# A change to a kernel

A Trainium2 kernel in raw Bass. Each change is traced through the code before it is run; then its result is given, and at the end why.

## The inputs

From the reference program:

~~~python
D_MODEL = 1024
BATCH = 1
SEQ = 2048
DEPTH = 1
GRID_W = 64
CTX_LEN = 256
DN_HEADS = 4
DN_HEAD_DIM = 128
DN_WIDTH = DN_HEADS * DN_HEAD_DIM
DN_CHUNK = 64
DN_CONV_W = 3
HY_WIDTH = 256
HY_BANDS = 16
HY_EMB = 1 + 2 * HY_BANDS
HY_ORDER = 64
HY_CONV_W = 3
HY_TARGET = 1e-2
HY_FAST = 0.3
HY_SLOW = 1.5
SC_WIDTH = 256
SC_CONV_W = 3
N_BRANCH = 3
A_COLS = 4 * DN_WIDTH + 4 * DN_HEADS
B_OFF = A_COLS
C_OFF = B_OFF + 3 * HY_WIDTH
G_OFF = C_OFF + 3 * SC_WIDTH
N_IN = G_OFF + N_BRANCH * D_MODEL
N_EXPERTS = 16
CAPACITY_FACTOR = 2
EXPERT_FF = 768
NORM_EPS = 1e-6
kernel_name = "hybrid_deltanet_hyena_shortconv_ecmoe_diffusion"
~~~

The reference program's inputs, by name, type and shape:

~~~text
x: float32 [1, 2048, 1024]
c: float32 [1, 1024]
ctx: float32 [1, 256, 1024]
c_ctx: float32 [1024]
ada_w: float32 [1, 1024, 6144]
ada_b: float32 [1, 6144]
norm1_g: float32 [1, 1024]
norm2_g: float32 [1, 1024]
w_in: float32 [1, 1024, 6672]
dn_conv_w: float32 [1, 3, 1536]
dn_a_log: float32 [1, 2, 4]
dn_dt_bias: float32 [1, 2, 4]
dn_norm_g: float32 [1, 128]
hy_conv_w: float32 [1, 3, 768]
hy_conv_b: float32 [1, 768]
hy_w1: float32 [1, 33, 64]
hy_b1: float32 [1, 64]
hy_w2: float32 [1, 64, 64]
hy_b2: float32 [1, 64]
hy_w3: float32 [1, 64, 512]
hy_freq: float32 [1, 64]
hy_d_bias: float32 [1, 256]
sc_conv_w: float32 [1, 3, 256]
w_branch_a: float32 [1, 512, 1024]
w_branch_b: float32 [1, 256, 1024]
w_branch_c: float32 [1, 256, 1024]
w_out: float32 [1, 1024, 1024]
router_w: float32 [1, 1024, 16]
exp_w_gate: float32 [1, 16, 1024, 768]
exp_w_up: float32 [1, 16, 1024, 768]
exp_w_down: float32 [1, 16, 768, 1024]
final_norm_g: float32 [1024]
~~~

## The kernel

This version passes the check below. Parts that the changes do not touch are left out, as marked.

~~~python
import math
from contextlib import ExitStack
import numpy as np
import concourse.bass as bass
from concourse import mybir
F32 = mybir.dt.float32
U32 = mybir.dt.uint32
ALU = mybir.AluOpType
ACT = mybir.ActivationFunctionType
AXX = mybir.AxisListType.X
ds = bass.ds
P = 128
D = 1024
KD = D // P
SEQ, CTX = 2048, 256
TOK = CTX + SEQ
TW = 512
NT = SEQ // TW
GRID_W = 64
HEADS, HD = 4, 128
DNW = HEADS * HD
A_COLS = 4 * DNW + 4 * HEADS
HW = 256
B_OFF = A_COLS
C_OFF = B_OFF + 3 * HW
G_OFF = C_OFF + 3 * HW
# ... lines 27 to 38 left out
R_HYW, R_HYB, R_SCW, R_HYD, R_DNW, R_MLP = 41, 59, 65, 71, 73, 109
N_ROWS = 112
# ... lines 41 to 44 left out
    ui, li, su, sl = r <= c, r >= c, r < c, r > c
# ... lines 46 to 95 left out
def build(nc, A, out, stop=99):
    scr = lambda name, shape: nc.dram_tensor(name, shape, F32).ap()
# ... lines 98 to 100 left out
    z_d, y_d = scr("z_d", (SEQ, HW)), scr("y_d", (SEQ, HW))
# ... lines 102 to 107 left out
    with ExitStack() as top:
        used = []
        def sem(name):
            used.append(nc.alloc_semaphore(name))
            return used[-1]
# ... lines 113 to 116 left out
        def sbt(stack, name, shape, dt=F32):
            return stack.enter_context(nc.sbuf_tensor(name, shape, dt))
        PS = [top.enter_context(nc.psum_tensor(f"bank{i}", [P, 512], F32)) for i in range(8)]
        settled = top.enter_context(nc.semaphore("settled"))
        def plainly(eng):
            eng.sem_inc(settled, 1)
        eye = sbt(top, "eye", [P, P])
        ones = sbt(top, "ones", [P, P])
        epst = sbt(top, "epst", [P, 1])
        cols = sbt(top, "cols", [P, N_ROWS])
# ... lines 127 to 129 left out
        PH = top.enter_context(ExitStack())
        hT = sbt(PH, "hT", [P, KD, SEQ])
        gst = top.enter_context(ExitStack())
        hTc = sbt(gst, "hTc", [P, KD, CTX])
        def h_of(k, off, n):
            return hTc[:, k, off:off + n] if off < CTX else hT[:, k, off - CTX:off - CTX + n]
# ... lines 136 to 163 left out
                def _(sp):
                    sp.dma_start(eye[:, :], A["t_eye"]).then_inc(rows_in, 16)
                    for b in range(4):
                        sp.dma_start(ada[:, b], A["ada_w"][0, :, b * 512:(b + 1) * 512].rearrange("(k p) c -> p k c", p=P)).then_inc(ada_in[b], 16)
                    sp.dma_start(cb[:, :, :], A["ctx"][0].rearrange("(j p) c -> p j c", p=P)).then_inc(x_in[0], 16)
                    for g in range(1, 5):
                        sp.wait_ge(ada_mm, g)
                        sp.dma_start(rows_of(g), A["x"][0, (g - 1) * TW:g * TW, :].rearrange("(j p) c -> p j c", p=P)).then_inc(x_in[g], 16)
# ... lines 172 to 431 left out
        toff = lambda n: 0 if n == 0 else CTX + (n - 1) * TW
# ... lines 433 to 439 left out
        with ExitStack() as st:
            TB, YB, SB, NTB = 3, 7, 4, 3
# ... lines 442 to 470 left out
            with nc.Block() as block:
# ... lines 472 to 568 left out
                def _(act):
# ... lines 570 to 602 left out
                    def to_nat(g):
                        r, w = turn_no[g], width(units[g][2])
                        act.wait_ge(tr_mm, r + 1)
                        if r >= NTB:
                            act.wait_ge(nat_st[r % NTB], nat_stored(r - NTB))
                        act.activation(nat[:, r % NTB, 0:w], PS[6 + r % 2][:, 0:w], ACT.Copy).then_inc(nat_ok, 1)
# ... lines 609 to 631 left out
                def _(dve):
# ... lines 633 to 655 left out
                    def normed(g):
                        q, w = norm_no[g], width(units[g][2])
                        scale = HD ** -0.5 if units[g][1] == 0 else 1.0
# ... lines 659 to 672 left out
                    def mod_out(b):
# ... lines 674 to 676 left out
                        dst = modb[:, b // 2, b % 2 * 512:(b % 2 + 1) * 512]
# ... lines 678 to 705 left out
                def _(sp):
                    sp.dma_start(wg[:, :, :], A["w_in"][0, :, 4 * DNW:A_COLS].rearrange("(k p) c -> p k c", p=P)).then_inc(gw_in, 16)
                    sp.dma_start(dtb[:, :], A["dn_dt_bias"].rearrange("a d h -> a (d h)").to_broadcast([P, 8])).then_inc(gw_in, 16)
                    sp.dma_start(alog[:, :], A["dn_a_log"].rearrange("a d h -> a (d h)").to_broadcast([P, 8])).then_inc(gw_in, 16)
                    sp.dma_start(tri[:, :, :], A["t_tri"]).then_inc(gw_in, 16)
# ... lines 711 to 781 left out
        with ExitStack() as st:
# ... lines 783 to 788 left out
            S, R, V, O = big("S", 2), big("R", 2), big("V", 2), big("O", 4)
# ... lines 790 to 801 left out
            def mixed(v, b, h, n, first):
                at = v[:, first, h, :]
                step = (1 - 2 * first) * HEADS * P + b
# ... lines 805 to 814 left out
            def turned(it, e, l, x):
                return it * (4 * (NL - 1)) + (e // 2 * (2 * (NL - 1)) + 2 * (l - 1) + x + 1)
# ... lines 817 to 828 left out
            with nc.Block() as block:
                @block.sync
                def _(sp):
# ... lines 832 to 842 left out
                    def step(it, w, inverse, more):
# ... lines 844 to 858 left out
                def _(pe):
# ... lines 860 to 925 left out
                    def step(it, w, inverse, more):
# ... lines 927 to 956 left out
                def _(act):
# ... lines 958 to 981 left out
                    def step(it, w, inverse, more):
# ... lines 983 to 986 left out
                def _(pool):
# ... lines 988 to 1012 left out
                    def step(it, w, inverse, more):
# ... lines 1014 to 1032 left out
                def _(dve):
# ... lines 1034 to 1047 left out
                    def base(it, e):
# ... lines 1049 to 1059 left out
                    def merges(it, e):
                        for l in range(NL):
# ... lines 1062 to 1066 left out
                            for x in halves:
                                dve.wait_ge(U_mm, merge(it, e, l, x))
                                t = mixed(T, b, 2 * x, 2, 0)
                                dve.tensor_tensor(t, t, PS[2 + x][:, 0:2 * P].rearrange("p (n t b) -> p n t b", t=2, b=b), ALU.subtract).then_inc(up_ok, 1)
# ... lines 1071 to 1074 left out
                    def step(it, w, inverse, more):
# ... lines 1076 to 1087 left out
                        if inverse:
                            base(it, nx)
                            attention(it, nx)
                        for e in es:
# ... lines 1092 to 1094 left out
                            dve.tensor_tensor(S[:, d], S[:, d], b4(5 + 2 * d), ALU.add).then_inc(s_ok, 1)
                            dve.wait_ge(o1_ok, item(it, e))
                            dve.tensor_tensor(O[:, e], O[:, e], b4(4 + 2 * d), ALU.add).then_inc(o_ok, 1)
                        if inverse:
                            merges(it, nx)
                    all_steps(dve, step)
        if stop == 5:
            return
        gst.close()
        recycle()
# ... lines 1105 to 1243 stand in the diff
        with ExitStack() as st:
            zb = sbt(st, "zb", [P, 2, HW])
            hb = sbt(st, "hb", [P, 2, 2 * HW])
            fw = sbt(st, "fw", [P, 2, NB, 2 * FK])
            az = sbt(st, "az", [2 * FK, 2, 3, NB, HW])
            b_in, b_free, a_mm, a_ev, a_st = [sem("b_in0"), sem("b_in1")], sem("b_free"), sem("a_mm"), sem("a_ev"), [sem("a_st0"), sem("a_st1")]
            NBLK = FN // NB
            LD = 16 * (2 * NB + 1)
            with nc.Block() as block:
                @block.sync
                def _(sp):
                    with sp.Fori(0, NBLK // 2) as i:
                        for b in range(2):
                            sp.wait_ge(b_free, i * 2 + b + 1)
                            for buf, src in ((zb, z_d), (hb, h_d)):
                                for n in range(NB):
                                    sp.dma_start(buf[n * FR:(n + 1) * FR, b], src.rearrange("(a n) c -> n a c", n=FN)[ds(i * 2 * NB + (b * NB + n), 1)]
                                                 .rearrange("n a c -> (n a) c")).then_inc(b_in[b], 16)
                            sp.dma_start(fw[:, b], A["t_fa"][:, ds(i * 2 + b, 1)].rearrange("p a n k -> p (a n) k")).then_inc(b_in[b], 16)
                @block.tensor
                def _(pe):
                    with pe.Fori(0, NBLK // 2) as i:
# ... lines 1266 to 1308 left out
        with ExitStack() as st:
# ... lines 1310 to 1316 left out
            with nc.Block() as block:
# ... lines 1318 to 1360 left out
                def _(act):
# ... lines 1362 to 1377 left out
                    dst = fb_d.rearrange("r n k c -> (r n) (k c)")
# ... lines 1379 to 1394 left out
                def _(pool):
                    def body(n, b, k):
                        for v in range(2):
                            pool.wait_ge(sp_pr, n * 4 + v * 2 + 5)
                            pool.tensor_tensor(yp[:, v, 0, :], yp[:, v, 0, :], yp[:, v, 1, :], ALU.add).then_inc(sp_y, 1)
                    blocks(pool, body)
        if stop == 9:
            return
        with ExitStack() as st:
# ... lines 1404 to 1408 left out
            with nc.Block() as block:
# ... lines 1410 to 1434 left out
                def _(dve):
# ... lines 1436 to 1441 left out
                    with dve.Fori(0, NBLK // 2) as i:
# ... lines 1443 to 1448 left out
                def _(act):
                    with act.Fori(0, NBLK // 2) as i:
                        for b in range(2):
                            act.wait_ge(d_ev, i * NB + b * (NB // 2) + NB // 2 + 4)
                            act.dma_start(y_d.rearrange("(a n) c -> a n c", n=FN)[:, ds(i * 2 * NB + b * NB, NB), :], ys[:, b]).then_inc(d_st[b], 16)
                    for b in range(2):
                        act.wait_ge(d_st[b], 16 * (NBLK // 2 + 1))
        if stop == 10:
# ... lines 1457 to 1462 stand in the diff
            yn, ty = sbt(st, "yn", [P, 2, 4, HW]), sbt(st, "ty", [P, 2, TW])
            o_in, o_free, sum_ok, osq_ok, oss_ok = [sem("o_in0"), sem("o_in1")], sem("o_free"), sem("sum_ok"), sem("osq_ok"), sem("oss_ok")
            oln, ort, on_ok, o_tr, ya_ok = sem("oln"), sem("ort"), sem("on_ok"), sem("o_tr"), sem("ya_ok")
            y_in, y_free, y_tr, y_ok1, y_ok2 = [sem("y_in0"), sem("y_in1")], sem("y_free"), sem("y_tr"), sem("y_ok1"), sem("y_ok2")
            with nc.Block() as block:
                @block.sync
                def _(sp):
                    with sp.Fori(0, 2) as i:
                        for b in range(2):
                            sp.wait_ge(y_free, i * 2 + b + 1)
                            sp.dma_start(yn[:, b], y_d[ds(i * 1024 + b * TW, TW), :].rearrange("(j p) c -> p j c", p=P)).then_inc(y_in[b], 16)
                    with sp.Fori(0, TILES // 2) as i:
                        for b in range(2):
                            sp.wait_ge(o_free, i * 2 + b + 1)
                            for buf, src, lead in ((ofb, o_d[0], CTX // P), (obb, o_d[1], CTX // P), (szb, sz_d, 0)):
                                sp.dma_start(buf[:, b], src[ds(i * 2 + (b + lead), 1)].rearrange("a p h t -> p (a h) t")).then_inc(o_in[b], 16)
                @block.gpsimd
                def _(pool):
                    with pool.Fori(0, 2) as i:
                        for b in range(2):
                            for h in range(2):
                                pool.wait_ge(y_ok1, i * 4 + b * 2 + h + 3)
                                plainly(pool)
                                v = x0T[:, h, ds(i * 1024 + b * TW, TW)]
                                pool.tensor_tensor(v, v, ty[:, h, :], ALU.mult).then_inc(y_ok2, 1)
                    with pool.Fori(0, TILES // 2) as i:
                        for b in range(2):
                            pool.wait_ge(o_in[b], i * 48 + 48)
                            pool.tensor_tensor(ofb[:, b], ofb[:, b], obb[:, b], ALU.add).then_inc(sum_ok, 1)
# ... lines 1492 to 1504 left out
                def _(dve):
# ... lines 1506 to 1508 left out
                    with dve.Fori(0, 2) as i:
                        for b in range(2):
                            for h in range(2):
                                dve.wait_ge(y_tr, i * 4 + b * 2 + h + 1)
                                dve.wait_ge(y_ok2, i * 4 + b * 2 + h + 1)
                                dve.scalar_tensor_tensor(ty[:, h, :], zT[:, h, ds(i * 1024 + b * TW, TW)], cols[:, R_HYD + h:R_HYD + h + 1],
                                                         PS[4 + h][:, :], ALU.mult, ALU.add).then_inc(y_ok1, 1)
                    with dve.Fori(0, TILES // 2) as i:
                        for b in range(2):
# ... lines 1518 to 1521 left out
                            dve.tensor_tensor(ofb[:, b], ofb[:, b], ss[:, b, :].unsqueeze(2).to_broadcast([P, HEADS, P]), ALU.mult).then_inc(on_ok, 1)
                            dve.wait_ge(o_tr, at)
                            dve.scalar_tensor_tensor(yaT[:, :, ds(i * 2 * P + b * P, P)], PS[b][:, :].rearrange("p (h t) -> p h t", t=P),
                                                     cols[:, R_NG:R_NG + 1], szb[:, b], ALU.mult, ALU.mult).then_inc(ya_ok, 1)
# ... lines 1526 to 1528 left out
                def _(pe):
                    pe.sem_inc(y_ok2, 2)
                    with pe.Fori(0, 2) as i:
                        for b in range(2):
                            pe.wait_ge(y_in[b], i * 16 + 16)
                            for h in range(2):
                                pe.wait_ge(y_ok1, i * 4 + b * 2 + h + 1)
                                for j in range(4):
                                    last = pe.transpose(PS[4 + h][:, j * P:(j + 1) * P], yn[:, b, j, h * P:(h + 1) * P], eye[:, :])
                                last.then_inc(y_tr, 1)
                            pe.wait_ge(y_tr, i * 4 + b * 2 + 2)
                            pe.sem_inc(y_free, 1)
                    with pe.Fori(0, TILES // 2) as i:
                        for b in range(2):
                            pe.wait_ge(on_ok, i * 2 + b + 1)
                            for h in range(HEADS):
                                last = pe.transpose(PS[b][:, h * P:(h + 1) * P], ofb[:, b, h, :], eye[:, :])
                            last.then_inc(o_tr, 1)
        if stop == 11:
# ... lines 1548 to 1554 stand in the diff
            raw_in, bw_in, mg_st = [sem("raw_in0"), sem("raw_in1")], [sem(f"bw_in{j}") for j in range(3)], [sem(f"mg_st{i}") for i in range(4)]
            p1_mm, p5_mm, c11_mm, u2_mm, c12_mm, u3_mm, c21_mm, o_mm = [sem(n) for n in ("p1_mm", "p5_mm", "c11_mm", "u2_mm", "c12_mm", "u3_mm", "c21_mm", "o_mm")]
            s1_ok, s2_ok, s3_ok, s4_ok = [sem(n) for n in ("s1_ok", "s2_ok", "s3_ok", "s4_ok")]
            t1_ok, t2_ok, t3_ok, t4_ok = [sem(n) for n in ("t1_ok", "t2_ok", "t3_ok", "t4_ok")]
            p1s_ok, p5s_ok, u2s_ok, c11_ok, c12_ok, c22_ok = [sem(n) for n in ("p1s_ok", "p5s_ok", "u2s_ok", "c11_ok", "c12_ok", "c22_ok")]
            sg_ok, pr_ok, add_ok = [[sem(f"{n}{i}") for i in range(4)] for n in ("sg_ok", "pr_ok", "add_ok")]
            quads = [(p, cp, j) for p in range(2) for cp in range(KD // 2) for j in range(3)]
            NQ = len(quads)
            QP = NQ // 2
            places = [(0, 0), (0, 1), (1, 1), (1, 0)]
            branch = [(yaT, 0, 4, "w_branch_a"), (x0T, 4, 2, "w_branch_b"), (ycT, 6, 2, "w_branch_c")]
            def w(q, r, c):
                return raw[:, q % 2, 4 * c:4 * c + 4, r * P:(r + 1) * P]
            def t(p, r, c):
                return hT[:, 4 * r:4 * r + 4, (2 * p + c) * TW:(2 * p + c + 1) * TW]
            X, Y, Z = [lambda q, b=b: PS[b + 3 * (q % 2)] for b in range(3)]
            O = lambda q, i: PS[6 + i % 2]
            sums = lambda q: sum(1 for v in quads[:q] if v[2] > 0)
            with nc.Block() as block:
                @block.sync
                def _(sp):
                    def load_raw(q):
                        _, cp, j = quads[q]
                        c0 = G_OFF + j * D + cp * 2 * P
                        sp.dma_start(raw[:, q % 2], A["w_in"][0, :, c0:c0 + 2 * P].rearrange("(k p) c -> p k c", p=P)).then_inc(raw_in[q % 2], 16)
# ... lines 1580 to 1602 left out
                def _(pe):
                    def product(bank, lhs, rhs, first):
                        for k in range(4):
                            mm = pe.matmul(bank[:, :], lhs[:, k, :], rhs[:, k, :], start=first and k == 0, stop=k == 3, skip_group_check=not first)
                        return mm
                    def branch_product(q, i):
                        p, cp, j = quads[q]
                        src, k0, nk, _ = branch[j]
# ... lines 1611 to 1615 left out
                        for k in range(nk):
                            mm = pe.matmul(O(q, i)[:, :], bw[:, k0 + k, r * P:(r + 1) * P], src[:, k, (2 * p + c) * TW:(2 * p + c + 1) * TW],
# ... lines 1618 to 1658 left out
                def _(act):
                    def kept(dst, bank, mm, ok, q):
                        act.wait_ge(mm, q + 1)
                        act.activation(dst[:, :], bank[:, :], ACT.Copy).then_inc(ok, 1)
# ... lines 1663 to 1683 left out
                def _(dve):
                    def gated(q, i):
                        dve.wait_ge(o_mm, 4 * q + i + 1)
                        dve.wait_ge(sg_ok[i], q + 1)
                        if quads[q][2] == 0:
                            if q >= 3:
                                dve.wait_ge(mg_st[i], 16 * (q // 3))
                            dst = mg[:, i, :]
                        else:
                            dst = sg[:, i, :]
                        dve.tensor_tensor(dst, sg[:, i, :], O(q, i)[:, :], ALU.mult).then_inc(pr_ok[i], 1)
                    def summed(q, i, bank, mm, other, other_ok, ok):
# ... lines 1696 to 1702 left out
                    def s1(q):
                        dve.wait_ge(raw_in[q % 2], 16 * (q // 2 + 1))
                        if q >= 1:
                            dve.wait_ge(p5_mm, q)
                        dve.tensor_tensor(S1[:, :, :], w(q, 1, 0), w(q, 1, 1), ALU.add).then_inc(s1_ok, 1)
                    def s2(q):
                        dve.wait_ge(s1_ok, q + 1)
                        if q >= 1:
                            dve.wait_ge(u2_mm, q)
                        dve.tensor_tensor(S2[:, :, :], S1[:, :, :], w(q, 0, 0), ALU.subtract).then_inc(s2_ok, 1)
                    def s3(q):
                        dve.wait_ge(s1_ok, q + 1)
                        dve.tensor_tensor(w(q, 1, 0), w(q, 0, 0), w(q, 1, 0), ALU.subtract).then_inc(s3_ok, 1)
                    def s4(q):
                        dve.wait_ge(s2_ok, q + 1)
                        if q >= 1:
                            dve.wait_ge(c12_mm, q)
                        dve.tensor_tensor(S4[:, :, :], w(q, 0, 1), S2[:, :, :], ALU.subtract).then_inc(s4_ok, 1)
                    def t1(p):
                        dve.wait_ge(p5_mm, QP * p)
                        dve.tensor_tensor(T1[:, :, :], t(p, 0, 1), t(p, 0, 0), ALU.subtract).then_inc(t1_ok, 1)
                    def t2(p):
                        dve.wait_ge(t1_ok, p + 1)
                        dve.wait_ge(u2_mm, QP * p)
                        dve.tensor_tensor(T2[:, :, :], t(p, 1, 1), T1[:, :, :], ALU.subtract).then_inc(t2_ok, 1)
                    def t3(p):
                        dve.wait_ge(t1_ok, p + 1)
                        dve.tensor_tensor(t(p, 0, 1), t(p, 1, 1), t(p, 0, 1), ALU.subtract).then_inc(t3_ok, 1)
                    def t4(p):
                        dve.wait_ge(t2_ok, p + 1)
                        dve.wait_ge(c21_mm, QP * p)
                        dve.tensor_tensor(T4[:, :, :], t(p, 1, 0), T2[:, :, :], ALU.subtract).then_inc(t4_ok, 1)
# ... lines 1735 to 1740 left out
                    for q in range(NQ + 1):
                        turn = q == QP - 1
# ... lines 1743 to 1774 left out
                def _(pool):
                    for q in range(NQ):
                        if quads[q][2] == 0:
                            continue
                        for i in range(4):
                            pool.wait_ge(pr_ok[i], q + 1)
                            pool.tensor_tensor(mg[:, i, :], mg[:, i, :], sg[:, i, :], ALU.add).then_inc(add_ok[i], 1)
# ... lines 1782 to 1791 left out
        with ExitStack() as st:
            XB, HB = 3, 3
# ... lines 1794 to 1797 left out
            s1 = sbt(st, "s1", [P, XB, 1])
# ... lines 1799 to 1803 left out
            with nc.Block() as block:
# ... lines 1805 to 1836 left out
                def _(pe):
# ... lines 1838 to 1842 left out
                    def turn(t):
                        pe.wait_ge(h2_ok, t + 1)
                        if t >= 1:
                            pe.wait_ge(h2_cp, t)
                        for k in range(KD):
                            last = pe.transpose(PS[4 + k // 4][:, k % 4 * P:(k % 4 + 1) * P], h2[:, t % HB, k * P:(k + 1) * P], eye[:, :])
                        last.then_inc(h2_tr, 1)
# ... lines 1850 to 2140 left out
                    def turn(i, b, at):
                        pe.wait_ge(xe_in[b], i * 32 + 32)
                        for k2 in range(KD // 2):
                            for k in (2 * k2, 2 * k2 + 1):
                                for j in range(2):
                                    last = pe.transpose(PS[k2][:, (k % 2 * 2 + j) * P:(k % 2 * 2 + j + 1) * P], xe[:, b, j, k * P:(k + 1) * P], eye[:, :])
                            last.then_inc(xe_tr, 1)
# ... lines 2148 to 2216 left out
                def _(sp):
                    for t in range(TILES):
                        sp.dma_start(x1b[:, t, :], x1_d[t * P:(t + 1) * P, :]).then_inc(n_in[t], 16)
                    for t in range(TILES):
                        sp.wait_ge(n_ok, t + 1)
                        sp.dma_start(out[0, t * P:(t + 1) * P, :], x1b[:, t, :]).then_inc(n_st, 16)
                    sp.wait_ge(n_st, 16 * TILES)
                @block.vector
                def _(dve):
                    for t in range(TILES):
                        dve.wait_ge(n_rt, t + 1)
                        dve.scalar_tensor_tensor(x1b[:, t, :], x1b[:, t, :], sf[:, t, :], fgb[:, :], ALU.mult, ALU.mult).then_inc(n_ok, 1)
# ... lines 2229 to 2254 left out
    A = {n: nc.dram_tensor(f"in_{n}", a.shape, F32, kind="ExternalInput").ap() for n, a in given.items()}
# ... lines 2256 to 2259 left out
~~~

## The check

Each version is built for the chip and then run in the instruction-level simulator with its race detector on. The run must end, and the outputs must be finite and agree with the reference within bounds. A version can fail by a data race, a semaphore race, a deadlock, NaN or inf, wrong values, a read of memory that it has not written, or a refusal by the build. The simulator fills memory that was never written with NaN and refuses most reads of bytes that still belong to an earlier tile.

## Change 1, to the kernel above

~~~diff
--- before.py
+++ after.py
@@ -1105,139 +1105,284 @@
         yst = top.enter_context(ExitStack())
         x0T = sbt(yst, "x0T", [P, 2, SEQ])
         ycT = sbt(yst, "ycT", [P, 2, SEQ])
-        yaT = sbt(yst, "yaT", [P, HEADS, SEQ])
-        zT = yaT[:, 0:2, :]
+        zT = sbt(yst, "zT", [P, 2, SEQ])
         with ExitStack() as st:
-            wh = sbt(st, "wh", [P, 6, KD, P])
-            x1s, cs = sbt(st, "x1s", [P, SEQ]), sbt(st, "cs", [P, SEQ])
-            tmp, tm2 = sbt(st, "tmp_h", [P, 2, TW]), sbt(st, "tm2", [P, TW])
-            nat = sbt(st, "nat_h", [P, 2, TW])
-            NH2 = 24
-            w_ok, w_free = [sem(f"wh_ok{k}") for k in range(6)], sem("wh_free")
-            mm_ok, ps_free, c1, c2, c3 = sem("mm_ok_h"), sem("ps_free_h"), sem("c1_h"), sem("c2_h"), sem("c3_h")
-            z_ok, z_tr, znat_ok, z_st, ch_ok, yc_ok, zc_ok = sem("z_ok"), sem("z_tr"), sem("znat_ok"), [sem("z_st0"), sem("z_st1")], sem("ch_ok"), sem("yc_ok"), sem("zc_ok")
-            kinds = [(kind, n) for kind in range(6) for n in range(NT)]
+            raw, S1, S2, S4 = sbt(st, "raw_h", [P, 2, KD, 2 * P]), *[sbt(st, n, [P, 4, P]) for n in ("S1_h", "S2_h", "S4_h")]
+            T1, T2, T3, T4 = [sbt(st, n, [P, 4, TW]) for n in ("T1_h", "T2_h", "T3_h", "T4_h")]
+            p1s, p5s, u2s = [sbt(st, n, [P, TW]) for n in ("p1s_h", "p5s_h", "u2s_h")]
+            cb, cs = sbt(st, "cb_h", [P, 3, TW]), sbt(st, "cs", [P, 4, TW])
+            tmp, tm2, nat = [sbt(st, n, [P, 2, TW]) for n in ("tmp_h", "tm2", "nat_h")]
+            raw_in, z_st = [sem("raw_in0_h"), sem("raw_in1_h")], [sem("z_st0"), sem("z_st1")]
+            p1_mm, p5_mm, c11_mm, u2_mm, c12_mm, u3_mm, c21_mm = [sem(n + "_h") for n in ("p1_mm", "p5_mm", "c11_mm", "u2_mm", "c12_mm", "u3_mm", "c21_mm")]
+            s1_ok, s2_ok, s3_ok, s4_ok, t1_ok, t2_ok, t3_ok, t4_ok = [sem(n + "_h") for n in ("s1_ok", "s2_ok", "s3_ok", "s4_ok", "t1_ok", "t2_ok", "t3_ok", "t4_ok")]
+            p1s_ok, p5s_ok, u2s_ok, c11_ok, c12_ok, c22_ok, x_free = [sem(n + "_h") for n in ("p1s_ok", "p5s_ok", "u2s_ok", "c11_ok", "c12_ok", "c22_ok", "x_free")]
+            prod_ok, mid_ok, tap_ok, post_ok, z_tr, znat_ok = [sem(n + "_h") for n in ("prod_ok", "mid_ok", "tap_ok", "post_ok", "z_tr", "znat_ok")]
+            quads = [(p, kind) for p in range(2) for kind in range(6)]
+            NQ, QP = 12, 6
+            places = [(0, 0), (0, 1), (1, 1), (1, 0)]
+            conv_kinds = (0, 1, 2, 5)
+            convs = lambda q, i: sum(4 for v in quads[:q] if v[1] in conv_kinds) + i + 1
+            prods = lambda q, i: 4 * quads[q][0] + i + 1
+            turned = lambda p, i: 4 * p + i + 1
+            def w(q, r, c):
+                return raw[:, q % 2, 4 * c:4 * c + 4, r * P:(r + 1) * P]
+            def t(p, r, c):
+                return hT[:, 4 * r:4 * r + 4, (2 * p + c) * TW:(2 * p + c + 1) * TW]
+            X, Y, Z = lambda q: PS[q % 2], PS[2], PS[3]
+            def at(v, q, i):
+                h, c = places[i]
+                return v[:, h, (2 * quads[q][0] + c) * TW:(2 * quads[q][0] + c + 1) * TW]
+            def summand(q, i):
+                kind = quads[q][1]
+                if kind == 3:
+                    return at(ycT, q, i)
+                if kind == 4:
+                    return cs[:, i, :]
+                return X(q)[:, :] if i == 3 else cb[:, i, :]
             with nc.Block() as block:
                 @block.sync
                 def _(sp):
-                    with sp.Fori(0, 2) as h:
-                        for kind in range(6):
-                            sp.wait_ge(w_free, h * 6 + kind + 1)
-                            sp.dma_start(wh[:, kind, :, :], A["w_in"][0, :, ds(h * P + (B_OFF + kind * HW), P)]
-                                         .rearrange("(k p) c -> p k c", p=P)).then_inc(w_ok[kind], 16)
+                    def load_raw(q):
+                        c0 = B_OFF + quads[q][1] * HW
+                        sp.dma_start(raw[:, q % 2], A["w_in"][0, :, c0:c0 + HW].rearrange("(k p) c -> p k c", p=P)).then_inc(raw_in[q % 2], 16)
+                    load_raw(0)
+                    load_raw(1)
+                    for q in range(1, NQ + 1):
+                        p, kind = quads[q - 1]
+                        if q + 1 < NQ:
+                            sp.wait_ge(c21_mm, q)
+                            load_raw(q + 1)
+                        if kind == 3:
+                            for i, (h, c) in enumerate(places):
+                                sp.wait_ge(znat_ok, turned(p, i))
+                                sp.dma_start(z_d[(2 * p + c) * TW:(2 * p + c + 1) * TW, h * P:(h + 1) * P].rearrange("(j p) c -> p j c", p=P),
+                                             nat[:, i % 2, :].rearrange("p (j c) -> p j c", c=P)).then_inc(z_st[i % 2], 16)
+                    for b in range(2):
+                        sp.wait_ge(z_st[b], 64)
                 @block.tensor
                 def _(pe):
-                    def turn(h, n):
-                        pe.wait_ge(z_ok, h * NT + n + 1)
-                        pe.wait_ge(znat_ok, h * NT + n + 1)
+                    def product(bank, lhs, rhs, first):
+                        for k in range(4):
+                            mm = pe.matmul(bank[:, :], lhs[:, k, :], rhs[:, k, :], start=first and k == 0, stop=k == 3, skip_group_check=not first)
+                        return mm
+                    def turn(q, i):
+                        p = quads[q][0]
+                        pe.wait_ge(post_ok, convs(q - 1, i))
+                        if turned(p, i) > 2:
+                            pe.wait_ge(znat_ok, turned(p, i) - 2)
                         for j in range(4):
-                            last = pe.transpose(PS[4 + n % 2][:, j * P:(j + 1) * P], tmp[:, n % 2, j * P:(j + 1) * P], eye[:, :])
+                            last = pe.transpose(PS[4 + i % 2][:, j * P:(j + 1) * P], at(zT, q, i)[:, j * P:(j + 1) * P], eye[:, :])
                         last.then_inc(z_tr, 1)
-                    with pe.Fori(0, 2) as h:
-                        for u, (kind, n) in enumerate(kinds):
-                            if n == 0:
-                                pe.wait_ge(w_ok[kind], h * 16 + 16)
-                            pe.wait_ge(ps_free, h * NH2 + u + 1)
-                            for k in range(KD):
-                                last = pe.matmul(PS[u % 4][:, :], wh[:, kind, k, :], h_of(k, toff(n + 1), TW),
-                                                 start=(k == 0), stop=(k == KD - 1))
-                            last.then_inc(mm_ok, 1)
-                            if n == NT - 1:
-                                pe.wait_ge(mm_ok, h * NH2 + u + 1)
-                                pe.sem_inc(w_free, 1)
-                            if 9 <= u < 13:
-                                turn(h, u - 9)
+                    for q in range(NQ):
+                        p, kind = quads[q]
+                        pe.wait_ge(raw_in[q % 2], 16 * (q // 2 + 1))
+                        if q >= 2:
+                            pe.wait_ge(x_free, q - 1)
+                        product(X(q), w(q, 0, 0), t(p, 0, 0), True).then_inc(p1_mm, 1)
+                        pe.wait_ge(s1_ok, q + 1)
+                        pe.wait_ge(t1_ok, p + 1)
+                        if q >= 1:
+                            pe.wait_ge(c12_ok, q)
+                        product(Z, S1, T1, True).then_inc(p5_mm, 1)
+                        if q >= 1:
+                            pe.wait_ge(c11_ok, q)
+                        product(Y, w(q, 0, 1), t(p, 1, 0), True).then_inc(c11_mm, 1)
+                        if kind == 3:
+                            turn(q, 0)
+                        pe.wait_ge(s2_ok, q + 1)
+                        pe.wait_ge(t2_ok, p + 1)
+                        pe.wait_ge(p1s_ok, q + 1)
+                        product(X(q), S2, T2, False).then_inc(u2_mm, 1)
+                        if kind == 3:
+                            turn(q, 1)
+                        pe.wait_ge(s4_ok, q + 1)
+                        pe.wait_ge(p5s_ok, q + 1)
+                        product(Z, S4, t(p, 1, 1), False).then_inc(c12_mm, 1)
+                        if kind == 3:
+                            turn(q, 2)
+                        pe.wait_ge(s3_ok, q + 1)
+                        pe.wait_ge(t3_ok, p + 1)
+                        pe.wait_ge(u2s_ok, q + 1)
+                        product(X(q), w(q, 1, 0), T3, False).then_inc(u3_mm, 1)
+                        if kind == 3:
+                            turn(q, 3)
+                        pe.wait_ge(t4_ok, p + 1)
+                        pe.wait_ge(c22_ok, q + 1)
+                        product(X(q), w(q, 1, 1), T4, False).then_inc(c21_mm, 1)
                 @block.scalar
                 def _(act):
-                    act.sem_inc(znat_ok, 2)
-                    for b in range(2):
-                        act.sem_inc(z_st[b], 16)
-                    with act.Fori(0, 2) as h:
-                        for u, (kind, n) in enumerate(kinds):
-                            sl = slice(n * TW, (n + 1) * TW)
-                            if kind == 5:
-                                act.wait_ge(ch_ok, h * NT + n + 1)
-                                act.wait_ge(yc_ok, h * NT + n + 1)
-                                plainly(act)
-                                act.activation(tm2[:, :], tmp[:, n % 2, :], ACT.Copy,
-                                               scale=cols[:, ds(h + (R_SCW + 2), 1)]).then_inc(c1, 1)
-                                continue
-                            act.wait_ge(mm_ok, h * NH2 + u + 1)
-                            plainly(act)
-                            src = PS[u % 4][:, :]
-                            if kind < 3:
-                                if kind == 2:
-                                    act.wait_ge(zc_ok, h * NT + n + 1)
-                                    act.wait_ge(z_tr, h * NT + n) if n else None
-                                    plainly(act)
-                                dst = (x0T[:, ds(h, 1), sl].rearrange("p a t -> p (a t)"), x1s[:, sl], tmp[:, n % 2, :])[kind]
-                                act.activation(dst, src, ACT.Identity, bias=cols[:, ds(h + (R_HYB + kind * 2), 1)],
-                                               scale=cols[:, ds(h + (R_HYW + 6 + kind * 2), 1)]).then_inc(c1, 1)
-                            elif kind == 3:
-                                act.activation(ycT[:, ds(h, 1), sl].rearrange("p a t -> p (a t)"), src, ACT.Copy).then_inc(c1, 1)
-                            else:
-                                act.activation(cs[:, sl], src, ACT.Copy).then_inc(c1, 1)
-                            if 10 <= u < 14:
-                                m = u - 10
-                                act.wait_ge(z_tr, h * NT + m + 1)
-                                act.wait_ge(z_st[m % 2], h * 32 + (m // 2) * 16 + 16)
-                                act.activation(nat[:, m % 2, :], PS[4 + m % 2][:, :], ACT.Copy).then_inc(znat_ok, 1)
-                                act.wait_ge(znat_ok, h * NT + m + 3)
-                                act.dma_start(z_d[m * TW:(m + 1) * TW, ds(h * P, P)].rearrange("(j p) c -> p j c", p=P),
-                                              nat[:, m % 2, :].rearrange("p (j c) -> p j c", c=P)).then_inc(z_st[m % 2], 16)
-                    for b in range(2):
-                        act.wait_ge(z_st[b], 80)
-                @block.gpsimd
-                def _(pool):
-                    pool.sem_inc(zc_ok, 2)
-                    with pool.Fori(0, 2) as h:
-                        for n in range(NT):
-                            pool.wait_ge(z_ok, h * NT + n + 1)
-                            plainly(pool)
-                            pool.tensor_copy(zT[:, ds(h, 1), n * TW:(n + 1) * TW].rearrange("p a t -> p (a t)"),
-                                             tmp[:, n % 2, :]).then_inc(zc_ok, 1)
+                    def kept(dst, bank, mm, used, ok, q):
+                        act.wait_ge(mm, q + 1)
+                        if q >= 1:
+                            act.wait_ge(used, q)
+                        act.activation(dst[:, :], bank[:, :], ACT.Copy).then_inc(ok, 1)
+                    def middle(q, i):
+                        p, kind = quads[q]
+                        h, c = places[i]
+                        if kind not in conv_kinds:
+                            return
+                        if kind == 5:
+                            act.wait_ge(prod_ok, prods(q, i))
+                            if convs(q, i) > 2:
+                                act.wait_ge(post_ok, convs(q, i) - 2)
+                            act.activation(tm2[:, i % 2, :], tmp[:, i % 2, :], ACT.Copy, scale=cols[:, R_SCW + 2 + h:R_SCW + 3 + h]).then_inc(mid_ok, 1)
+                            return
+                        act.wait_ge((c11_ok, c12_ok, c22_ok, c21_mm)[i], q + 1)
+                        if kind == 2 and convs(q, i) > 2:
+                            act.wait_ge(post_ok, convs(q, i) - 2)
+                        dst = (at(x0T, q, i), at(zT, q, i), tmp[:, i % 2, :])[kind]
+                        act.activation(dst, summand(q, i), ACT.Identity, bias=cols[:, R_HYB + kind * 2 + h:R_HYB + kind * 2 + h + 1],
+                                       scale=cols[:, R_HYW + 6 + kind * 2 + h:R_HYW + 6 + kind * 2 + h + 1]).then_inc(mid_ok, 1)
+                    def to_nat(q, i):
+                        p, kind = quads[q]
+                        if kind != 3:
+                            return
+                        act.wait_ge(z_tr, turned(p, i))
+                        if turned(p, i) > 2:
+                            act.wait_ge(z_st[i % 2], 16 * ((turned(p, i) - 1) // 2))
+                        act.activation(nat[:, i % 2, :], PS[4 + i % 2][:, :], ACT.Copy).then_inc(znat_ok, 1)
+                    for q in range(NQ):
+                        if q >= 1:
+                            middle(q - 1, 3)
+                        kept(p1s, X(q), p1_mm, c11_ok, p1s_ok, q)
+                        kept(p5s, Z, p5_mm, c22_ok, p5s_ok, q)
+                        middle(q, 0)
+                        to_nat(q, 0)
+                        kept(u2s, X(q), u2_mm, c12_ok, u2s_ok, q)
+                        middle(q, 1)
+                        to_nat(q, 1)
+                        to_nat(q, 2)
+                        middle(q, 2)
+                        to_nat(q, 3)
+                    middle(NQ - 1, 3)
                 @block.vector
                 def _(dve):
-                    dve.sem_inc(w_free, 6)
-                    dve.sem_inc(yc_ok, 1)
-                    dve.sem_inc(ps_free, 4)
-                    with dve.Fori(0, 2) as h:
-                        for u, (kind, n) in enumerate(kinds):
-                            at = h * NH2 + u + 1
-                            sl = slice(n * TW, (n + 1) * TW)
-                            if kind in (3, 4):
-                                dve.wait_ge(c1, at)
-                                dve.sem_inc(ps_free, 1)
-                                dve.sem_inc(c2, 1)
-                                dve.sem_inc(c3, 1)
-                                continue
-                            grid = lambda v: v.rearrange("p (r c) -> p r c", c=GRID_W)
-                            if kind == 5:
-                                dve.wait_ge(mm_ok, at)
-                                if n == 0:
-                                    dve.wait_ge(zc_ok, h * NT + NT + 2)
-                                dve.tensor_tensor(tmp[:, n % 2, :], cs[:, sl], PS[u % 4][:, :], ALU.mult).then_inc(ch_ok, 1)
-                                src, t, base, step = grid(tmp[:, n % 2, :]), grid(tm2[:, :]), R_SCW, 2
-                                dve.wait_ge(ch_ok, h * NT + n + 1)
-                                dve.sem_inc(ps_free, 1)
-                            else:
-                                dst = (x0T[:, ds(h, 1), sl].rearrange("p a t -> p (a t)"), x1s[:, sl], tmp[:, n % 2, :])[kind]
-                                src, t, base, step = grid(PS[u % 4][:, :]), grid(dst), R_HYW + kind * 2, 6
-                            dve.wait_ge(c1, at)
-                            dve.scalar_tensor_tensor(t[:, :, 1:GRID_W], src[:, :, 0:GRID_W - 1], cols[:, ds(h + base, 1)],
-                                                     t[:, :, 1:GRID_W], ALU.mult, ALU.add).then_inc(c2, 1)
-                            dve.wait_ge(c2, at)
-                            dve.scalar_tensor_tensor(t[:, :, 0:GRID_W - 1], src[:, :, 1:GRID_W], cols[:, ds(h + (base + 2 * step), 1)],
-                                                     t[:, :, 0:GRID_W - 1], ALU.mult, ALU.add).then_inc(c3, 1)
-                            dve.wait_ge(c3, at)
-                            if kind < 3:
-                                dve.sem_inc(ps_free, 1)
-                            if kind == 2:
-                                dve.tensor_tensor(tmp[:, n % 2, :], tmp[:, n % 2, :], x1s[:, sl], ALU.mult).then_inc(z_ok, 1)
-                            if kind == 5:
-                                yc = ycT[:, ds(h, 1), sl].rearrange("p a t -> p (a t)")
-                                dve.tensor_tensor(yc, yc, tm2[:, :], ALU.mult).then_inc(yc_ok, 1)
-                                dve.wait_ge(yc_ok, h * NT + n + 2)
+                    def summed(q, i, bank, mm, other, other_ok, ok):
+                        dve.wait_ge(mm, q + 1)
+                        dve.wait_ge(other_ok, q + 1)
+                        if q >= 1 and quads[q - 1][1] in conv_kinds:
+                            dve.wait_ge(post_ok, convs(q - 1, i))
+                        dve.tensor_tensor(summand(q, i), bank[:, :], other[:, :], ALU.add).then_inc(ok, 1)
+                    def product_of(q, i):
+                        if quads[q][1] != 5:
+                            return
+                        if i == 3:
+                            dve.wait_ge(c21_mm, q + 1)
+                        else:
+                            dve.wait_ge((c11_ok, c12_ok, c22_ok)[i], q + 1)
+                        if i < 2:
+                            dve.wait_ge(post_ok, convs(q - 3, 3))
+                        else:
+                            dve.wait_ge(post_ok, convs(q, i - 2))
+                        if i == 3:
+                            dve.wait_ge(x_free, q)
+                        last = dve.tensor_tensor(tmp[:, i % 2, :], cs[:, i, :], summand(q, i), ALU.mult)
+                        last.then_inc(prod_ok, 1)
+                    def post(q, i):
+                        p, kind = quads[q]
+                        h, c = places[i]
+                        if kind in (3, 4):
+                            if i == 3:
+                                dve.wait_ge(c21_mm, q + 1)
+                                dve.tensor_copy(summand(q, i), X(q)[:, :]).then_inc(x_free, 1)
+                            return
+                        grid = lambda v: v.rearrange("p (r c) -> p r c", c=GRID_W)
+                        if kind == 5:
+                            src, to, base, step = grid(tmp[:, i % 2, :]), grid(tm2[:, i % 2, :]), R_SCW + h, 2
+                        else:
+                            src, to, base, step = grid(summand(q, i)), grid((at(x0T, q, i), at(zT, q, i), tmp[:, i % 2, :])[kind]), R_HYW + kind * 2 + h, 6
+                        n = convs(q, i)
+                        dve.wait_ge(mid_ok, n)
+                        dve.scalar_tensor_tensor(to[:, :, 1:GRID_W], src[:, :, 0:GRID_W - 1], cols[:, base:base + 1], to[:, :, 1:GRID_W],
+                                                 ALU.mult, ALU.add).then_inc(tap_ok, 1)
+                        dve.wait_ge(tap_ok, 2 * n - 1)
+                        last = dve.scalar_tensor_tensor(to[:, :, 0:GRID_W - 1], src[:, :, 1:GRID_W], cols[:, base + 2 * step:base + 2 * step + 1],
+                                                        to[:, :, 0:GRID_W - 1], ALU.mult, ALU.add)
+                        last.then_inc(tap_ok, 1)
+                        dve.wait_ge(tap_ok, 2 * n)
+                        if kind == 2:
+                            dve.tensor_tensor(at(zT, q, i), at(zT, q, i), tmp[:, i % 2, :], ALU.mult).then_inc(post_ok, 1)
+                        elif kind == 5:
+                            dve.tensor_tensor(at(ycT, q, i), at(ycT, q, i), tm2[:, i % 2, :], ALU.mult).then_inc(post_ok, 1)
+                        else:
+                            dve.sem_inc(post_ok, 1)
+                        if i == 3:
+                            dve.sem_inc(x_free, 1)
+                    def s1(q):
+                        dve.wait_ge(raw_in[q % 2], 16 * (q // 2 + 1))
+                        if q >= 1:
+                            dve.wait_ge(p5_mm, q)
+                        dve.tensor_tensor(S1[:, :, :], w(q, 1, 0), w(q, 1, 1), ALU.add).then_inc(s1_ok, 1)
+                    def s2(q):
+                        dve.wait_ge(s1_ok, q + 1)
+                        if q >= 1:
+                            dve.wait_ge(u2_mm, q)
+                        dve.tensor_tensor(S2[:, :, :], S1[:, :, :], w(q, 0, 0), ALU.subtract).then_inc(s2_ok, 1)
+                    def s3(q):
+                        dve.wait_ge(s1_ok, q + 1)
+                        dve.tensor_tensor(w(q, 1, 0), w(q, 0, 0), w(q, 1, 0), ALU.subtract).then_inc(s3_ok, 1)
+                    def s4(q):
+                        dve.wait_ge(s2_ok, q + 1)
+                        if q >= 1:
+                            dve.wait_ge(c12_mm, q)
+                        dve.tensor_tensor(S4[:, :, :], w(q, 0, 1), S2[:, :, :], ALU.subtract).then_inc(s4_ok, 1)
+                    def t1(p):
+                        if p:
+                            dve.wait_ge(p5_mm, QP * p)
+                        dve.tensor_tensor(T1[:, :, :], t(p, 0, 1), t(p, 0, 0), ALU.subtract).then_inc(t1_ok, 1)
+                    def t2(p):
+                        dve.wait_ge(t1_ok, p + 1)
+                        if p:
+                            dve.wait_ge(u2_mm, QP * p)
+                        dve.tensor_tensor(T2[:, :, :], t(p, 1, 1), T1[:, :, :], ALU.subtract).then_inc(t2_ok, 1)
+                    def t3(p):
+                        if p:
+                            dve.wait_ge(u3_mm, QP * p)
+                        dve.tensor_tensor(T3[:, :, :], t(p, 1, 1), t(p, 0, 1), ALU.subtract).then_inc(t3_ok, 1)
+                    def t4(p):
+                        dve.wait_ge(t2_ok, p + 1)
+                        if p:
+                            dve.wait_ge(c21_mm, QP * p)
+                        dve.tensor_tensor(T4[:, :, :], t(p, 1, 0), T2[:, :, :], ALU.subtract).then_inc(t4_ok, 1)
+                    t1(0)
+                    s1(0)
+                    s2(0)
+                    t2(0)
+                    s4(0)
+                    s3(0)
+                    for q in range(NQ + 1):
+                        turn = q == QP - 1
+                        if q >= 1:
+                            product_of(q - 1, 3)
+                            post(q - 1, 2)
+                        if q % QP == 0 and q < NQ:
+                            t4(q // QP)
+                        if q < NQ:
+                            summed(q, 0, Y, c11_mm, p1s, p1s_ok, c11_ok)
+                            product_of(q, 0)
+                        if q >= 1:
+                            post(q - 1, 3)
+                        if q == NQ:
+                            break
+                        if q + 1 < NQ:
+                            s1(q + 1)
+                            s3(q + 1)
+                        if q % QP == 0:
+                            t3(q // QP)
+                        if turn:
+                            t1(1)
+                        summed(q, 1, Z, c12_mm, u2s, u2s_ok, c12_ok)
+                        product_of(q, 1)
+                        post(q, 0)
+                        if q + 1 < NQ:
+                            s2(q + 1)
+                        if turn:
+                            t2(1)
+                        summed(q, 2, X(q), u3_mm, p5s, p5s_ok, c22_ok)
+                        product_of(q, 2)
+                        if q + 1 < NQ:
+                            s4(q + 1)
+                        post(q, 1)
         if stop == 7:
             return
         EV = NB + NB // 2
@@ -1457,6 +1602,7 @@
             return
         recycle()
         TILES = SEQ // P
+        yaT = sbt(yst, "yaT", [P, HEADS, SEQ])
         with ExitStack() as st:
             ofb, obb, szb, sqb = [sbt(st, n, [P, 2, HEADS, P]) for n in ("ofb", "obb", "szb", "sqb")]
             ss = sbt(st, "ss_o", [P, 2, HEADS])
@@ -1548,7 +1694,8 @@
             return
         with ExitStack() as st:
             raw, S1, S2, S4 = sbt(st, "raw_w", [P, 2, KD, 2 * P]), *[sbt(st, n, [P, 4, P]) for n in ("S1", "S2", "S4")]
-            T1, T2, T4 = [sbt(st, n, [P, 4, TW]) for n in ("T1", "T2", "T4")]
+            T1, T2 = [zT[:, x, :].rearrange("p (k t) -> p k t", t=TW) for x in range(2)]
+            T4 = sbt(st, "T4", [P, 4, TW])
             bw = sbt(st, "bw", [P, KD, 2 * P])
             p1s, p5s, u2s = [sbt(st, n, [P, TW]) for n in ("p1s", "p5s", "u2s")]
             sg, mg = sbt(st, "sg_m", [P, 4, TW]), sbt(st, "mg", [P, 4, TW])
~~~

### Trace

1. The hunks, in order.
 - yaT leaves this point; zT becomes its own [P,2,SEQ] tile.
 - The hyena/short-conv stage is rewritten from two `Fori` trips to 12 unrolled Winograd quads. New buffers are raw, S1/S2/S4, T1–T4, p1s/p5s/u2s, cb, cs, tmp, tm2, nat. Banks: X = PS[q%2], Y = PS[2], Z = PS[3], transposes in PS[4+i%2]. There are 32 semaphores; gpsimd is unused.
 - yaT is allocated before stage 11.
 - In the merge stage T1 and T2 become views of zT.

2. Space. The new stage per partition: raw 16384, S 6144, T 32768, p1s/p5s/u2s 6144, cb 6144, cs 8192, tmp/tm2/nat 12288, total 88064. With x0T/ycT/zT 49152 and hT 65536 that is 202752 bytes. The old merge stage held 77824 + 65536 + 65536 = 208896 with the same permanent tiles, and it built. The new merge stage is 61440 + 81920 + 65536 = 208896, the same number. Both fit.

3. Algebra. X = P1 + S2·T2 + S3·T3 + A22·T4, with T4 = B21 − T2, whose sign turns the usual subtraction into the accumulation. C11 = Y + p1s, C12 = Z + u2s, C22 = X + p5s, C21 = X, matching `places` (0,0),(0,1),(1,1),(1,0). T3 has its own tile, so hT stays intact for the merge stage. Column 256·kind from B_OFF, and `base + 2 * step` (+12 for hyena, +4 for short conv), name the same weights and tap rows as before.

4. PSUM order. P1 goes to X; u2 waits `p1s_ok`, u3 waits `u2s_ok`, c21 waits `c22_ok`. Z: c12 waits `p5s_ok`, and the next P5 waits `c12_ok >= q`. Y: `c11_ok >= q`. X of quad q-2 is reused at q under `x_free >= q-1`. For convolved kinds the increment follows `tap_ok >= 2n`, so ScalarE's read (through mid_ok) and VectorE's reads are over; for kinds 3 and 4 the copy itself increments. `start` is set only on the first product's k = 0; the other products add, which the PSUM page of the Trainium skill permits, as it does a synchronised read in mid-group. No bank is touched by two engines at once.

5. First trips. Prelude: t1, s1, s2, t2, s4, s3 of 0. q=0: t4(0); summed(0,0) needs c11_mm 1 and p1s_ok 1; s1(1) needs p5_mm 1; s3(1); t3(0); summed(0,1) needs c12_mm 1 and u2s_ok 1; post(0,0) needs mid_ok 1; s2(1); summed(0,2) needs u3_mm 1, which needs t3_ok 1, already issued. ScalarE does p1s, p5s, middle(0,0), u2s, middle(0,1), middle(0,2). c21_mm 1 lets SP load raw(2) into slot 0, whose VectorE readers were already ordered through s4_ok and s3_ok. q=1: post(0,2), summed(1,0), post(0,3) with middle(0,3) done. This advances without a cycle.

6. Does tmp in kind 2 block? middle(2,0) waits post_ok 7, which post(1,2) gives at the head of trip 2. middle(2,2) waits 9, given by post(2,0) before summed(2,2). middle(2,3) waits 10, given at the end of trip 2. Every giver is ahead of its waiter.

7. The z turn looks like a deadlock: SP stores z of quad 3 only after `c21_mm >= 4`, while to_nat(3,2) waits z_st[0] 16. PE's quad 3 needs znat_ok 1 for turn 2 and 2 for turn 3; to_nat 0 and 1 provide these with no z_st wait. u2s(3) precedes to_nat(3,1) on ScalarE, so u3, summed(3,2) and c21(3) proceed while ScalarE stands at to_nat(3,2). SP then issues stores 0 and 1, and the rest follow. For p=1, to_nat(9,0) waits 32 (stores of p=0) and to_nat(9,2) waits 48, issued after c21_mm 10. Four stores per semaphore make the final 64. Each later store on a semaphore waits through to_nat for the earlier one, so no two share it in flight.

8. Kind 5, q=5. product_of(5,0) waits c11_ok 6 and post_ok 12; products 2 and 3 wait post_ok 13 and 14 before tmp is reused. cs[:,3] and ycT's fourth place were written by copies that increment only x_free: does anything order the read? `dve.wait_ge(x_free, q)` with q=5 covers both copies, ahead of post(5,3). It also settles the copy's increment before that post's `sem_inc(x_free)`. cb at q=5 has no post wait, but its last users, post(2,i), waited tap_ok, and ScalarE's reads preceded mid_ok.

9. Turn to p=1. Trip 5: t1(1) waits p5_mm 6, t2(1) waits u2_mm 6. Trip 6: t4(1) waits c21_mm 6 and precedes summed(6,0); t3(1) waits u3_mm 6. PE's quad 6 waits t1_ok, t2_ok, t3_ok and t4_ok at 2. Last trip 12: product_of(11,3) waits c21_mm 12, post_ok 30 and x_free 11, all given; post(11,2) and post(11,3) end it.

10. post_ok mixes increments: tensor_tensor completions give 13–16 in quad 5, and `dve.sem_inc(post_ok, 1)` gives 17 in quad 6. Could that sequencer increment overtake 15 or 16 and satisfy summed(6,2)'s wait for 15? Ahead of it stand post(5,3)'s taps and `dve.wait_ge(tap_ok, 2 * n)` with n=17, met by an instruction issued on VectorE after both tensor_tensors. The PSUM page calls the VectorE queue strict FIFO, and the VectorE page has the next op normally wait for the pipe to empty, so a later op's finished tap implies the earlier ops are done, unless the race detector takes no order from completions on one engine. No printed line waits post_ok 16 directly; this remains the one weak point. The 1→2 transition has sem_inc first in program order.

11. Operands. Each VectorE instruction takes at most one PSUM input; all partitions start at 0; the DMAs are plain loads and stores on SP. `X, Y, Z = lambda q: PS[q % 2], PS[2], PS[3]` parses as three values, a lambda and two banks.

12. Later uses. Stage 11 reads zT, fully written by post(2,i) and post(8,i) at all eight places, and writes the separate yaT. T1/T2 overwrite zT only in the merge block, after its last reader. The views are [P,4,512], as the products index them.

13. Weighing: no certain fault appears. The riskiest new read is cs[:,3], closed by `dve.wait_ge(x_free, q)`; the residual doubt is the mixed increments of post_ok, ordered through the tap_ok wait behind VectorE's FIFO. The forecast is a pass, with a semaphore race as the likeliest alternative.

Verdict before the run: it passes the check (chance of passing: 77 in 100).

### Result

The version passed the check. It also gave the right result on a Trainium2 chip.

## Why change 1 passed

A near version deadlocked:

~~~text
DeadlockException: Deadlock detected!
simulate(): machine quiescent with 23 timeline(s) still parked — deadlock:
  Core 0: DVE waits for an instruction of its own.
  The program has branches, so an instruction said to be still to come may never run.
  Core 0: DVE is stuck at I-7577 (TensorTensor, kernel.py:1278): x_free_h (Sem126) is 4 and must be >= 5. DVE I-7579 (TensorCopy, kernel.py:1286) would add 1, but comes 1 instruction after this wait, on the same engine; 7 more instructions would add to it.
[cut]
~~~

From that version to this one:

~~~diff
--- before.py
+++ after.py
@@ -1275,5 +1275,6 @@
                         else:
                             dve.wait_ge(post_ok, convs(q, i - 2))
-                        dve.wait_ge(x_free, q)
+                        if i == 3:
+                            dve.wait_ge(x_free, q)
                         last = dve.tensor_tensor(tmp[:, i % 2, :], cs[:, i, :], summand(q, i), ALU.mult)
                         last.then_inc(prod_ok, 1)
~~~

The place most easily broken is the wait in `product_of`, because VectorE must give itself the count it waits for. The fourth place of quads 3 and 4 is copied from X by `dve.tensor_copy(summand(q, i), X(q)[:, :]).then_inc(x_free, 1)` in `post(q, 3)`. Only `product_of(q, 3)` reads `cs[:, 3, :]`, so places 0 to 2 do not need `dve.wait_ge(x_free, q)`; they are covered by `c11_ok`, `c12_ok` and `c22_ok`.

In trip 5 VectorE runs `summed(5, 0)`, `product_of(5, 0)`, then `post(4, 3)`. Quads 0 to 3 have given `x_free` 4. In the near version `product_of(5, 0)` asked for 5 ahead of the copy of quad 4. The message says so: I-7577 sees 4 and needs 5, and TensorCopy I-7579 comes later "on the same engine". The 7 further increments are quads 5 to 11.

`if i == 3:` moves the wait to the head of trip 6, after `post(4, 3)`. At quad 11 it asks for 11 in trip 12, and `post(10, 3)` ran in trip 11. The rule, from the code and the message: an in-order engine's wait on its own increment must stand after the instruction that gives it.

The trace in hindsight. The forecast was right. Step 8 decided it by naming the copies that "increment only x_free" and `dve.wait_ge(x_free, q)` as their order. It did not place the giver, `post(4, 3)`, against the waiter at q=5, nor say that `if i == 3:` is what keeps the wait from blocking; step 9 checked only x_free 11 at the last trip. The pass settles step 10's doubt for the checker: its race detector accepted the mix of `dve.sem_inc(post_ok, 1)` and tensor_tensor increments. That pass proves nothing about the chip, where the reported right result shows only that the run came out right.

To carry over. When a software-pipelined loop makes an in-order engine wait on a semaphore that the same engine increments, list the calls of one trip in order and check that each wait's count is given earlier. Check also that the wait covers only the slices that need it.
